# Two gated feed-forward blocks around an attention and state-space mixer

A Trainium2 kernel in Tile, and a series of changes to it. Each change is traced through the code, then its result is given.

The kernel runs one layer over 512 tokens of width 1024: a gated feed-forward, a mixer and a second gated feed-forward, each followed by a normalised residual update of the four `h` tiles. Most matmul operands are split into a high and a low F32R part, and `mm3` adds three products per term in PSUM banks drawn from the eight slots of tag `ps`. In each `ffn` the first `direct` hidden blocks use plain projections, and `pairs` computes the remaining ones with seven half-size products on operand sums from `input_sums`. PE and Pool issue in program order throughout, while ACT and DVE work may be reordered except in the opening block of `layer`. Data dependences and slots are tracked by Tile, and a tile's slot returns after its last access; generators in `Tables` are advanced between steps to interleave table work.

## The inputs

The reference program's inputs, by name, type and shape:

~~~text
x: float32 [1, 512, 1024]
ffn1_pre_g: float32 [1, 1024]
ffn1_w_gate: float32 [1, 1024, 2816]
ffn1_w_up: float32 [1, 1024, 2816]
ffn1_w_down: float32 [1, 2816, 1024]
ffn1_post_g: float32 [1, 1024]
mix_pre_g: float32 [1, 1024]
w_in: float32 [1, 1024, 2048]
lam_re: float32 [1, 32, 64]
lam_im: float32 [1, 32, 64]
log_dt: float32 [1, 32]
b_re: float32 [1, 32, 64, 16]
b_im: float32 [1, 32, 64, 16]
c_re: float32 [1, 32, 16, 64]
c_im: float32 [1, 32, 16, 64]
d_skip: float32 [1, 32, 16]
w_glu: float32 [1, 512, 512]
b_glu: float32 [1, 512]
attn_out_g: float32 [1, 512]
ssm_out_g: float32 [1, 512]
w_out: float32 [1, 1024, 1024]
mix_post_g: float32 [1, 1024]
ffn2_pre_g: float32 [1, 1024]
ffn2_w_gate: float32 [1, 1024, 2816]
ffn2_w_up: float32 [1, 1024, 2816]
ffn2_w_down: float32 [1, 2816, 1024]
ffn2_post_g: float32 [1, 1024]
~~~

## The kernel

This version passes the check below. Parts that the changes do not touch are left out, as marked.

~~~python
import math
from contextlib import ExitStack
import numpy as np
import concourse.bass as bass
import concourse.tile as tile
from concourse import mybir
F32 = mybir.dt.float32
F32R = mybir.dt.float32r
AF = mybir.ActivationFunctionType
OP = mybir.AluOpType
AX = mybir.AxisListType
PSUM = bass.MemoryType.PSUM
P = 128
S = 512
D = 1024
F = 2816
NF = F // P
NK = D // P
EPS = 1e-6
H = 256
class Core:
    def __init__(self, tc, ctx):
# ... lines 23 to 25 left out
        self.const = ctx.enter_context(tc.tile_pool(name="const", bufs=1))
        self.ps = ctx.enter_context(tc.tile_pool(name="ps", bufs=8, space=PSUM))
        self.wk = ctx.enter_context(tc.tile_pool(name="wk", bufs=1))
        self.wp = ctx.enter_context(tc.tile_pool(name="wp", bufs=4))
        self.ident = self.const.tile([P, P], F32, name="ident")
        self.h = [self.const.tile([P, D], F32, name=f"h{t}") for t in range(4)]
        self.xh = self.const.tile([P, NK, S], F32R, name="xh")
        self.xl = self.const.tile([P, NK, S], F32R, name="xl")
        self.mhalf = self.const.tile([P, 1], F32, name="mhalf")
# ... lines 35 to 37 left out
    def bank(self, name):
        self.n += 1
        return self.ps.tile([P, 512], F32, tag="ps", name=f"{name}_{self.n}")
    def small(self, name, w=1):
        self.n += 1
        return self.wk.tile([P, w], F32, tag=f"sm{w}", bufs=12 if w == 1 else 8, name=f"{name}_{self.n}")
    def rsqrt(self, ss, add):
        v, rs = self.small("v"), self.small("rs")
        if ss.shape[1] == 2:
            self.nc.vector.scalar_tensor_tensor(v, ss[:, 0:1], add, ss[:, 1:2], op0=OP.add, op1=OP.add)
        else:
            self.nc.vector.tensor_reduce(v, ss, AX.X, OP.add)
            self.nc.vector.tensor_scalar(v, v, add, None, op0=OP.add)
        self.nc.gpsimd.tensor_tensor(rs, v, self.mhalf, OP.pow)
        return rs
    def t512(self, name):
        self.n += 1
        return self.wk.tile([P, 512], F32, tag="t512", bufs=6, name=f"{name}_{self.n}")
    def gain(self, row, scale=None):
        nc = self.nc
        self.n += 1
        g = self.wk.tile([P, D], F32, tag="g", bufs=2, name=f"g_{self.n}")
        self.tc.keep_in_program_order(nc.sync.dma_start(g, row.partition_broadcast(P)))
        if scale is not None:
            nc.vector.tensor_scalar(g, g, scale, None, op0=OP.mult)
        return g
    def load(self, src, w=1024):
        self.n += 1
        raw = self.wp.tile([P, 1024], F32, tag="w0", bufs=3, name=f"w0_{self.n}")[:, :w]
        self.nc.sync.dma_start(raw, src)
        return raw
    def weight(self, src, w=1024, raw=None, pool=None, eng=None):
        nc = self.nc
        if raw is None:
            raw = self.load(src, w)
        self.n += 1
        hi, lo = ((pool or self.wp).tile([P, 1024], F32R, tag=f"w{i}", name=f"w{i}_{self.n}")[:, :w] for i in (1, 2))
        nc.scalar.activation(hi, raw, AF.Copy)
        (eng or nc.vector).tensor_tensor(lo, raw, hi.bitcast(F32), OP.subtract)
        return hi, lo
    def pre_norm(self, t, g, on_dve=False):
        nc = self.nc
        ss = self.small("ss", 2)
        xn = [self.t512("xn") for _ in range(2)]
        with self.tc.high_priority(PRIO):
            for q in range(2):
                src = self.h[t][:, 512 * q:512 * q + 512]
                if on_dve:
                    nc.vector.tensor_tensor_reduce(xn[q], src, src, 1.0, 0.0, OP.mult, OP.add, ss[:, q:q + 1])
                else:
                    nc.scalar.activation(xn[q], src, AF.Square, accum_out=ss[:, q:q + 1])
            rs = self.rsqrt(ss, D * EPS)
            for q in range(2):
                c = slice(512 * q, 512 * q + 512)
                nc.vector.scalar_tensor_tensor(xn[q], self.h[t][:, c], rs, g[q] if isinstance(g, list) else g[:, c],
                                               op0=OP.mult, op1=OP.mult)
        def transposes():
            with self.tc.high_priority(PRIO):
                for q in range(2):
                    self.turn(t, q, xn[q])
        return transposes
    def turn(self, t, q, xn):
        nc = self.nc
        pt = self.bank("tp")
        for j in range(4):
            nc.tensor.transpose(pt[:, j * P:(j + 1) * P], xn[:, j * P:(j + 1) * P], self.ident)
        p3 = pt.rearrange("p (k c) -> p k c", k=4)
        hi, lo = (x[:, 4 * q:4 * q + 4, t * P:(t + 1) * P] for x in (self.xh, self.xl))
        nc.scalar.activation(hi, p3, AF.Copy)
        nc.vector.tensor_tensor(lo, p3, hi.bitcast(F32), OP.subtract)
    def open_x(self, ctx, gcol):
        pool = ctx.enter_context(self.tc.tile_pool(name="xf", bufs=1, reuse_waits="tile"))
        self.xf = [pool.tile([P, NK, H], F32, name=f"xf{j}") for j in range(2)]
        self.gcol = gcol
    def turn_x(self, t, q, rows):
        nc = self.nc
        pt = self.bank("tp")
        for j in range(4):
            nc.tensor.transpose(pt[:, j * P:(j + 1) * P], rows[:, j * P:(j + 1) * P], self.ident)
        k = slice(4 * q, 4 * q + 4)
        f = self.xf[t // 2][:, k, t % 2 * P:t % 2 * P + P]
        nc.vector.tensor_tensor(f, pt.rearrange("p (k c) -> p k c", k=4),
                                self.gcol[:, k].unsqueeze(2).to_broadcast([P, 4, P]), OP.mult)
        nc.scalar.activation(self.xh[:, k, t * P:(t + 1) * P], f, AF.Copy)
    def low_x(self, t, q):
        k = slice(4 * q, 4 * q + 4)
        c = slice(t * P, (t + 1) * P)
        f = self.xf[t // 2][:, k, t % 2 * P:t % 2 * P + P]
        self.nc.vector.tensor_tensor(self.xl[:, k, c], f, self.xh[:, k, c].bitcast(F32), OP.subtract)
    def norm_x(self, t, on_dve=False):
        nc = self.nc
        ss = self.small("ss", 2)
        xn = [self.t512("xn") for _ in range(2)]
        with self.tc.high_priority(PRIO):
            for q in range(2):
                self.square(t, q, xn[q], ss, on_dve)
            rs = self.rsqrt(ss, D * EPS)
            for q in range(2):
                nc.scalar.activation(xn[q], self.h[t][:, 512 * q:512 * q + 512], AF.Copy, scale=rs)
        def transposes():
            with self.tc.high_priority(PRIO):
                for q in range(2):
                    self.turn_x(t, q, xn[q])
                    self.low_x(t, q)
        return transposes
    def square(self, t, q, junk, ss, on_dve):
        src = self.h[t][:, 512 * q:512 * q + 512]
        if on_dve:
            self.nc.vector.tensor_tensor_reduce(junk, src, src, 1.0, 0.0, OP.mult, OP.add, ss[:, q:q + 1])
        else:
            self.nc.scalar.activation(junk, src, AF.Square, accum_out=ss[:, q:q + 1])
    def late_norm(self, banks):
        nc = self.nc
        v = nc.vector
        diag = self.t512("diag")
        for t in range(2):
            v.tensor_scalar(diag[:, t * P:(t + 1) * P], self.ident, self.rs[t], None, op0=OP.mult)
        pb = banks[-1][:, H:]
        nc.tensor.matmul(pb, nc.const_aps.tensor(1.0, [P, P], F32), diag[:, :H], start=True, stop=True)
        rsb = self.t512("rsb")[:, :H]
        nc.scalar.activation(rsb, pb, AF.Copy)
        for b in banks:
            v.tensor_tensor(b[:, :H], b[:, :H], rsb, OP.mult)
        for q in range(2):
            k = slice(4 * q, 4 * q + 4)
            f = self.xf[0][:, k]
            v.tensor_tensor(f, f, rsb.unsqueeze(1).to_broadcast([P, 4, H]), OP.mult)
            nc.scalar.activation(self.xh[:, k, :H], f, AF.Copy)
            v.tensor_tensor(self.xl[:, k, :H], f, self.xh[:, k, :H].bitcast(F32), OP.subtract)
    def mm3(self, out, ah, al, bh, bl, first, last):
        nc = self.nc
        nc.tensor.matmul(out, ah, bh, start=first, stop=False)
        nc.tensor.matmul(out, ah, bl, start=False, stop=False)
        nc.tensor.matmul(out, al, bh, start=False, stop=last)
    def proj_T(self, units, out, cols, ks=range(NK)):
        hi, lo = units
        c0, c1 = cols
        for k in ks:
            self.mm3(out[:, c0:c1], hi[:, k * P:(k + 1) * P], lo[:, k * P:(k + 1) * P],
                     self.xh[:, k, c0:c1], self.xl[:, k, c0:c1], k == 0, k == NK - 1)
    def halves(self, units, hooks, by_part=False):
        for half in range(2):
            for i, (u, pb) in enumerate(units):
                if half == 0 and i == 0 and by_part:
                    pairs = ((u[0], self.xh), (u[0], self.xl), (u[1], self.xh))
                    for n, (a, b) in enumerate(pairs):
                        for k in range(NK):
                            self.nc.tensor.matmul(pb[:, :H], a[:, k * P:(k + 1) * P], b[:, k, :H],
                                                  start=n == 0 and k == 0, stop=n == 2 and k == NK - 1)
                else:
                    self.proj_T(u, pb, (half * H, half * H + H))
                if half == 0:
                    for f in hooks.get(i, ()):
                        f()
            if half == 0 and by_part:
                self.late_norm([pb for u, pb in units])
    def open_ffn(self, ctx, tab):
        def pool(name, c, bufs=1):
            self.n += 1
            return c.enter_context(self.tc.tile_pool(name=f"{name}_{self.n}", bufs=bufs, reuse_waits="tile"))
# ... lines 198 to 200 left out
        self.filler = None
        if tab is not None:
            self.filler = tab.steps(pool("tab", self.top), self.nc.vector)
        def drain():
            for _ in self.filler or ():
                pass
            self.filler = None
            self.top.close()
            self.top = ExitStack()
        def first():
            drain()
            self.late = pool("hidb", low).tile([P, NF - HALF_F, S], F32, name=f"late_{self.n}")
            self.sum = pool("sum", self.top)
        def second():
            drain()
            p = pool("split", self.top, 3)
            if tab is not None:
                self.filler = tab.rest(pool("rest", self.top), self.xsum, self.nc.vector)
            return p
        def third():
            drain()
            low.close()
            below.close()
            return pool("last", self.top, LAST)
        self.open_first, self.open_second, self.open_third = first, second, third
    def ring(self, tag, n, dt):
        base = 3 if tag == "w0" else 4
        i = self.turns[tag] = self.turns.get(tag, -1) + 1
        self.n += 1
        own = i % (base + n) < base
        return (self.wp if own else self.sum).tile([P, 1024], dt, tag=tag, bufs=base if own else n, name=f"{tag}_{self.n}")
    def parts(self, src):
        nc = self.nc
        hi, lo = self.ring("w1", 1, F32R), self.ring("w2", 1, F32R)
        nc.scalar.activation(hi, src, AF.Copy)
        nc.vector.tensor_tensor(lo, src, hi.bitcast(F32), OP.subtract)
        return hi, lo
    def input_sums(self):
        nc = self.nc
        v = nc.vector
        self.n += 1
        tt = [self.xsum.tile([P, 2, 4, H], F32R, tag=f"t{i}", name=f"t{i}_{self.n}") for i in (1, 2, 4)]
        tt = [(t[:, 0], t[:, 1]) for t in tt]
        x = (self.xh, self.xl)
        moving = {1: (*x, 0, 0), 2: (*x, 4, 0), 3: (*x, 4, H), 7: (*x, 0, H),
                  5: (*tt[0], 0, 0), 6: (*tt[1], 0, 0), 4: (*tt[2], 0, 0)}
        if self.xf is not None:
            (b11, b21), (b12, b22) = ((f[:, 0:4], f[:, 4:8]) for f in self.xf)
            self.xf = None
            def parts(f, hi, lo):
                nc.scalar.activation(hi, f, AF.Copy)
                v.tensor_tensor(lo, f, hi.bitcast(F32), OP.subtract)
            v.tensor_tensor(b22, b22, b12, OP.subtract)
            v.tensor_tensor(b12, b12, b11, OP.subtract)
            parts(b12, *tt[0])
            v.tensor_tensor(b11, b22, b11, OP.add)
            parts(b11, *tt[1])
            v.tensor_tensor(b21, b21, b11, OP.subtract)
            parts(b21, *tt[2])
            return lambda: parts(b22, x[0][:, 0:4, H:], x[1][:, 0:4, H:]), moving
        def at(x, a, b, r):
            return x[:, 4 * a + 2 * r:4 * a + 2 * r + 2, H * b:H * b + H]
        def whole(a, b, r):
            f = self.t512("b").rearrange("p (k c) -> p k c", k=2)
            v.tensor_tensor(f, at(self.xh, a, b, r).bitcast(F32), at(self.xl, a, b, r).bitcast(F32), OP.add)
            return f
        def sub(f, g, hi, lo):
            v.tensor_tensor(f, f, g, OP.subtract)
            nc.scalar.activation(hi, f, AF.Copy)
            v.tensor_tensor(lo, f, hi.bitcast(F32), OP.subtract)
        for r in range(2):
            t1, t2, t4 = ([x[:, 2 * r:2 * r + 2] for x in t] for t in tt)
            b11, b12 = whole(0, 0, r), whole(0, 1, r)
            sub(b12, b11, *t1)
            b22 = whole(1, 1, r)
            sub(b22, b12, *t2)
            b21 = whole(1, 0, r)
            sub(b21, b22, *t4)
        def third():
            for r in range(2):
                b22, b12 = whole(1, 1, r), whole(0, 1, r)
                sub(b22, b12, at(self.xh, 0, 1, r), at(self.xl, 0, 1, r))
        return third, moving
    def weight_sums(self, raws, spare):
# ... lines 285 to 291 left out
        for d, (ra, rb), s1 in zip(w, raws, spare):
            self.n += 1
            x = [self.sum.tile([P, 512], F32R, tag=f"s1{j}", bufs=2, name=f"s1{j}_{self.n}") for j in "hl"]
# ... lines 295 to 298 left out
        for d, (ra, rb), s1 in zip(w, raws, spare):
            v.tensor_tensor(rb[:, p], ra[:, p], rb[:, p], OP.subtract)
            v.tensor_tensor(ra[:, p], s1, ra[:, p], OP.subtract)
            v.tensor_tensor(ra[:, r], ra[:, r], ra[:, p], OP.subtract)
            c = self.parts(ra)
# ... lines 304 to 308 left out
    def pairs(self, wgu, f0, hidden, sums, done):
# ... lines 310 to 312 left out
        lo, hi = slice(0, H), slice(H, 512)
        banks = [[self.bank(n) for n in ("c11", "c21", "c12", "p5")] for m in range(2)]
        for m in range(2):
            for i in (1, 2):
                nc.tensor.matmul(banks[m][i][:, lo], self.xh[:, 0, :P], self.xh[:, 0, lo], start=True, stop=True)
        third, x = sums
        for fa in range(f0, NF, 2):
# ... lines 320 to 327 left out
            def product(m, i, out, first, last):
                ah, al, ka = w[m][i]
                bh, bl, kb, c = x[i]
                for k in range(4):
                    s = slice((ka + k) * P, (ka + k + 1) * P)
                    t = slice(c, c + H)
                    for n, (l, r) in enumerate(((ah, bh), (ah, bl), (al, bh))):
                        nc.tensor.matmul(out, l[:, s], r[:, kb + k, t], start=first and k == 0 and n == 0,
                                         stop=last and k == 3 and n == 2, skip_group_check=True)
            p5, c22 = [None, None], [None, None]
            for i in (1, 5, 6, 2, 7, 3, 4):
                for m in range(2):
                    c11, c21, c12, tmp = (b[:, lo] for b in banks[m])
                    product(m, i, {1: c11, 2: c11, 5: tmp, 3: c12}.get(i, c21), i in (1, 5), i in (5, 2, 3, 4))
                    with self.tc.high_priority(PRIO):
                        if i == 1:
                            nc.scalar.activation(c21, c11, AF.Copy)
                        elif i == 5:
                            p5[m] = self.t512("p5")[:, lo]
                            nc.scalar.activation(p5[m], tmp, AF.Copy)
                        elif i == 6:
                            v.tensor_tensor(c12, c21, p5[m], OP.add)
                        elif i == 7:
                            c22[m] = self.t512("c22")[:, lo]
                            v.tensor_tensor(c22[m], c21, p5[m], OP.add)
                if i in (2, 7, 3, 4):
                    f, h = {2: (0, 0), 7: (1, 1), 3: (0, 1), 4: (1, 0)}[i]
                    src = c22 if i == 7 else [banks[m][{2: 0, 3: 2, 4: 1}[i]][:, lo] for m in range(2)]
                    done(fa + f, h, *src)
    def ffn(self, wgu, wd, gains, tail, hooks, first, direct, store=None):
        nc = self.nc
        hidden, gpost, pools, sums = [], [], [], []
        def evac(f, pg, pu):
            sg = self.t512("sg")
            h = self.hid.tile([P, S], F32, name=f"h{f}_{self.n}", tag=f"h{f}")
            nc.scalar.activation(sg, pg, AF.Silu)
            nc.vector.tensor_tensor(h, sg, pu, OP.mult)
            hidden.append(h)
            if f == 3:
                gpost.extend(gains())
            for _ in range(STEPS.get(f, 0)):
                next(self.filler or iter(()), None)
            if f == max(1, direct - 4):
                sums.append(self.input_sums())
            if f == direct - 2:
                self.open_first()
        NS = 2
        us = [(u, self.bank("gu")) for u in first]
        self.halves(us, hooks, self.xf is not None)
        for f in range(NS):
            evac(f, us[2 * f][1], us[2 * f + 1][1])
        for f in range(NS, direct):
            ug, uu = self.weight(wgu[f, 0]), self.weight(wgu[f, 1])
            pg, pu = self.bank("pg"), self.bank("pu")
            self.proj_T(ug, pg, (0, S))
            self.proj_T(uu, pu, (0, S))
            evac(f, pg, pu)
        hidden.extend(self.hid.tile([P, S], F32, name=f"h{f}_{self.n}", tag=f"h{f}") for f in range(direct, HALF_F))
        hidden.extend(self.late[:, f] for f in range(NF - HALF_F))
        def done(f, half, pg, pu):
            sg = self.t512("sg")[:, :H]
            c = slice(half * H, half * H + H)
            nc.scalar.activation(sg, pg, AF.Silu)
            nc.vector.tensor_tensor(hidden[f][:, c], sg, pu, OP.mult)
        self.pairs(wgu, direct, hidden, sums[0], done)
        pools.append(self.open_second())
        def split(k, pool, bufs):
            hi, lo = (pool.tile([P, S], F32R, tag=f"s{j}", bufs=bufs, name=f"s{j}_{self.n}") for j in "hl")
            nc.scalar.activation(hi, hidden[k], AF.Copy)
            nc.vector.tensor_tensor(lo, hidden[k], hi.bitcast(F32), OP.subtract)
            return hi, lo
        def mm(t, d, k, a, w):
            c = slice(d * 512, (d + 1) * 512)
            self.mm3(acc[t][d], a[0][:, t * P:(t + 1) * P], a[1][:, t * P:(t + 1) * P], w[0][:, c], w[1][:, c],
                     k == order[0], k == order[-1])
        order = [*range(HALF_F, NF), *range(HALF_F)]
        acc = [[self.bank("d") for d in range(2)] for t in range(4)]
        held = []
        for i, k in enumerate(order):
            if i == NF - HALF_F:
                pools.append(self.open_third())
            last = i >= NF - LAST
            a = split(k, pools[-1], 3 if len(pools) == 1 else LAST + 2)
            w = self.weight(wd[k], pool=pools[-1] if last else None)
            if last:
                held.append((k, a, w))
                continue
            for t in range(4):
                for d in range(2):
                    mm(t, d, k, a, w)
            for _ in range({0: 3, 1: 2}.get(i, 1)):
                next(self.filler or iter(()), None)
        def finish(t):
            ss = self.small("ssp", 2)
            f = [self.t512("fd") for d in range(2)]
            for d in range(2):
                for k, a, w in held:
                    mm(t, d, k, a, w)
                with self.tc.high_priority(PRIO):
                    nc.scalar.activation(self.t512("junk"), acc[t][d], AF.Square, accum_out=ss[:, d:d + 1])
                    nc.vector.scalar_tensor_tensor(f[d], acc[t][d], 16.0, gpost[0][:, 512 * d:512 * d + 512],
                                                   op0=OP.mult, op1=OP.mult)
            with self.tc.high_priority(PRIO):
                rs = self.rsqrt(ss, D * EPS)
                for d in range(2):
                    c = slice(512 * d, 512 * d + 512)
                    nc.vector.scalar_tensor_tensor(self.h[t][:, c], f[d], rs, self.h[t][:, c], op0=OP.mult, op1=OP.add)
                    if store is not None and (d == 1 or t == 3):
                        c = c if t == 3 else slice(0, D)
                        nc.sync.dma_start(store[t * P:(t + 1) * P, c], self.h[t][:, c])
        left = []
        for t in range(4):
            finish(t)
            f = tail(t) if tail is not None else None
            if f is not None:
                left.append(f)
            if t in (1, 2) and left:
# ... lines 445 to 447 left out
LAST = 5
DIRECT1 = 8
STEPS = {1: 1, 2: 1, 3: 2, 4: 2, 5: 4}
DIRECT2 = 4
PRIO = 400
HALF_F = 11
def lay_gate_up(wg, wu):
    def one(w):
        return w.reshape(NK, P, NF, P).transpose(2, 1, 0, 3).reshape(NF, P, NK * P)
    return np.ascontiguousarray(np.stack([one(wg), one(wu)], axis=1))
DRAM = bass.MemoryType.DRAM
E32 = float(np.float32(math.e))
EDEL = math.log(math.e) - math.log(E32)
MAGIC = 12582912.0
# ... lines 462 to 464 left out
PIF = 3.1415925
def cmul(eng, ore, oim, ar, ai, br, bi, t1, t2):
    eng.tensor_tensor(t1, ar, br, OP.mult)
    eng.tensor_tensor(t2, ai, bi, OP.mult)
    eng.tensor_tensor(ore, t1, t2, OP.subtract)
    eng.tensor_tensor(t1, ar, bi, OP.mult)
    eng.tensor_tensor(t2, ai, br, OP.mult)
    eng.tensor_tensor(oim, t1, t2, OP.add)
class Tables:
    def __init__(self, core, ctx, lam, bpad, bturn, cpad, dcol, i32):
        self.core, self.nc = core, core.nc
        self.lam, self.bpad, self.bturn, self.cpad, self.dcol, self.i32 = lam, bpad, bturn, cpad, dcol, i32
        dp = ctx.enter_context(core.tc.tile_pool(name="tabdram", bufs=1, space=DRAM))
        self.si = [dp.tile([4, P, 512], F32, name=f"si{j}") for j in range(2)]
        self.ca = [dp.tile([4, P, 512], F32, name=f"ca{j}") for j in range(2)]
        self.e = [dp.tile([4, P, 512], F32, name=f"e{j}") for j in range(2)]
        self.m = dp.tile([4, P, 224], F32, name="m")
        self.w = dp.tile([2, 4, 16 * P], F32, name="win")
        self.sm = core.const.tile([P, 16, 22], F32, name="ssm_small")
        self.ns = 0
    def s16(self):
        self.ns += 1
        return self.sm[:, :, self.ns - 1]
    def powe(self, x):
        nc = self.nc
        y, c = self.s16(), self.tmp
        nc.gpsimd.tensor_tensor(y, self.ebase, x, OP.pow)
        nc.vector.tensor_scalar(c, x, EDEL, 1.0, op0=OP.mult, op1=OP.add)
        nc.vector.tensor_tensor(y, y, c, OP.mult)
        return y
    def scalars(self, pool):
# ... lines 496 to 499 left out
        pk = pool.tile([P, 48], F32, name="lam")
# ... lines 501 to 542 left out
    def steps(self, pool, vec):
        nc, core = self.nc, self.core
        self.scalars(pool)
        def bc(a, *n):
            a = a.unsqueeze(2) if len(n) == 1 else a
            return a.to_broadcast([P, 16, n[0]])
        win = pool.tile([P, 2, 4, 16], F32, name="win")
        wt = [pool.tile([P, 16], F32, name=f"wt{j}") for j in range(2)]
        vec.tensor_copy(win[:, 0, 3], self.fr)
        vec.tensor_copy(win[:, 1, 3], self.fi)
        for s in (2, 1, 0):
            cmul(vec, win[:, 0, s], win[:, 1, s], self.ar, self.ai, win[:, 0, s + 1], win[:, 1, s + 1], *wt)
        yield
        ab = [pool.tile([P, 16, 32], F32, name=f"ab{j}") for j in range(2)]
        t1, t2 = (pool.tile([P, 512], F32, name=f"tt{j}").rearrange("p (c x) -> p c x", c=16) for j in range(2))
        b0 = [pool.tile([P, 16, 32], F32, name=f"b0{j}") for j in range(2)]
        for j in range(2):
            core.tc.keep_in_program_order(nc.sync.dma_start(b0[j].rearrange("p c x -> p (c x)"), self.bpad[j]))
        cx = [pool.tile([P, 16, 5, 32], F32, name=f"cx{j}") for j in range(2)]
        for j in range(2):
            core.tc.keep_in_program_order(nc.sync.dma_start(cx[j][:, :, 0], self.cpad[j].rearrange("p (c x) -> p c x", c=16)))
        cmul(vec, ab[0], ab[1], bc(self.fr, 32), bc(self.fi, 32), b0[0], b0[1], t1, t2)
        vec.tensor_scalar(cx[1][:, :, 0], cx[1][:, :, 0], -1.0, None, op0=OP.mult)
        yield
        for s in range(4):
            a_r, a_i = bc(self.ar, 32), bc(self.ai, 32)
            re, mi = cx[0][:, :, s], cx[1][:, :, s]
            vec.tensor_tensor(t1, re, a_r, OP.mult)
            vec.tensor_tensor(t2, mi, a_i, OP.mult)
            vec.tensor_tensor(cx[0][:, :, s + 1], t1, t2, OP.add)
            vec.tensor_tensor(t1, mi, a_r, OP.mult)
            vec.tensor_tensor(t2, re, a_i, OP.mult)
            vec.tensor_tensor(cx[1][:, :, s + 1], t1, t2, OP.subtract)
            yield
        dc = pool.tile([P, 4], F32, name="dcol")
        core.tc.keep_in_program_order(nc.sync.dma_start(dc, self.dcol))
        i32 = pool.tile([P, 32], F32, name="i32")
        core.tc.keep_in_program_order(nc.sync.dma_start(i32, self.i32))
        pt = core.bank("si")
        nc.tensor.transpose(pt[:, :P], win.rearrange("p j s c -> p (j s c)"), core.ident)
        ws = core.t512("ws")[:, :P]
        nc.scalar.activation(ws, pt[:, :P], AF.Copy)
        nc.sync.dma_start(self.w.rearrange("j s (c x) -> (j s c) x", c=16), ws)
        for q in range(4):
            mst = pool.tile([P, 224], F32, name=f"mst{q}")
            nc.vector.memset(mst, 0.0)
            pm = core.bank("m")
            for j in range(2):
                for c in range(4):
                    nc.tensor.matmul(pm[32 * c:32 * c + 32, :P], ab[j][:, 4 * q + c],
                                     cx[j][:, 4 * q + c, 0:4].rearrange("p a b -> p (a b)"),
                                     start=j == 0, stop=j == 1)
# ... lines 595 to 598 left out
                nc.sync.dma_start(self.ca[j][q].rearrange("p (c x) -> p c x", c=4),
                                    cx[j][:, 4 * q:4 * q + 4, 1:5].rearrange("p c a b -> p c (a b)"))
            yield
    def rest(self, pool, wide, vec):
        nc, core = self.nc, self.core
        tt = wide.tile([P, 2, 512], F32, tag="t4", name="ett")
        tt = [tt[:, j] for j in range(2)]
        et = [wide.tile([P, 16, P], F32, tag=f"t{j + 1}", name=f"e{j}") for j in range(2)]
        vec.tensor_copy(et[0][:, :, 0], self.u4r)
        vec.tensor_copy(et[1][:, :, 0], self.u4i)
        n = 1
        while n < P:
            for lo in range(0, n, 32):
                m = min(32, n - lo)
                s1, s2 = (t[:, :16 * m].rearrange("p (c x) -> p c x", c=16) for t in tt)
                cmul(vec, et[0][:, :, n + lo:n + lo + m], et[1][:, :, n + lo:n + lo + m],
                     et[0][:, :, lo:lo + m], et[1][:, :, lo:lo + m],
                     et[0][:, :, n - 1:n].to_broadcast([P, 16, m]), et[1][:, :, n - 1:n].to_broadcast([P, 16, m]), s1, s2)
                yield
            n *= 2
        for q in range(4):
            for j in range(2):
                nc.sync.dma_start(self.e[j][q].rearrange("p (c x) -> p c x", c=4), et[j][:, 4 * q:4 * q + 4])
        for q in range(4):
            f, b = ([pool.tile([P, 512], F32, tag=f"{n}{j}", name=f"{n}{j}_{q}") for j in range(2)] for n in "fb")
            c = slice(512 * q, 512 * q + 512)
            for j in range(2):
                for s in range(4):
                    nc.sync.dma_start(f[j][32 * s:32 * s + 32], self.w[j, s:s + 1, c].partition_broadcast(32))
                nc.sync.dma_start(b[j], self.bturn[j, :, c])
            t = [pool.tile([P, 512], F32, tag=f"st{j}", name=f"st{j}_{q}") for j in range(2)]
            st = [core.t512("st") for j in range(2)]
            cmul(vec, *st, *f, *b, *t)
            for j in range(2):
                nc.sync.dma_start(self.si[j][q], st[j])
            yield
PRIO_A = 5000
ORDER = """k0a X0 q0 X1 k0b v0 Y0 v1 S0 X2 v2 v3 S1 T0 Y1 k1a X3 k1b q1 P0 T1 q2a S2 Y2 S3 q2b P1 T2 k2 P2
T3 Y3 S4 S5 q3a q3b k3a k3b T4 P3 G0 S6 T5 S7 P4 G1 A0 T6 P5 G2 A1 P6 T7 G3 P7 A3 A2"""
def mixer(core, tab, wq, wv, ws, woa, woz, wg, cols, rmat, gpost, tail, hooks, ahead):
    nc, tc = core.nc, core.tc
    ctxl, ctxa, ctxb = ExitStack(), ExitStack(), ExitStack()
    DP = ctxl.enter_context(tc.tile_pool(name="mixd", bufs=1, space=DRAM))
    L = ctxl.enter_context(tc.tile_pool(name="mixl", bufs=1, reuse_waits="tile"))
    A = ctxa.enter_context(tc.tile_pool(name="mixa", bufs=1, reuse_waits="tile"))
    v = nc.vector
    cc = L.tile([P, 12], F32, name="cols")
    nc.sync.dma_start(cc, cols)
    ga, gz, bg = cc[:, 0:4], cc[:, 4:8], cc[:, 8:12]
    hb = L.tile([P, 4], F32, name="hb")
    v.tensor_scalar(hb, bg, 0.5, None, op0=OP.mult)
    rm = A.tile([P, 512], F32, name="rm")
    nc.sync.dma_start(rm, rmat)
    ones = L.tile([P, 1], F32, name="ones")
    v.memset(ones, 1.0)
    mh4 = L.tile([P, 4], F32, name="mh4")
    v.memset(mh4, -0.5)
    qs = L.tile([P, 4], F32, name="qs")
# ... lines 657 to 659 left out
    sd = DP.tile([4, P, 4, P], F32, name="sd")
    yd = DP.tile([4, P, 4, P], F32, name="yd")
    u4 = [A.tile([P, 4, P], F32, name=f"u4_{q}") for q in range(4)]
    quad = lambda name: core.t512(name).rearrange("p (c j) -> p c j", c=4)
    us = [(core.weight(ws[q]), core.bank("s")) for q in range(4)]
    core.halves(us, hooks)
    for q, (u, pb) in enumerate(us):
        sp = quad("sperm")
        nc.scalar.activation(sp, pb.rearrange("p (j t) -> p t j", t=4), AF.Copy)
        nc.sync.dma_start(sd[q], sp)
        for t in range(4):
            nc.sync.dma_start(u4[q][32 * t:32 * t + 32], sd[q].rearrange("(c r) t j -> t r c j", c=4)[t])
    qk = {}
    kl = [A.tile([P, S], F32R, name=f"kl{e}") for e in range(2)]
    for e in range(2):
        v.memset(kl[e][64 - 64 * e:128 - 64 * e].bitcast(F32), 0.0)
    def project(j, m, part):
        if part != "b":
            qk[j] = core.weight(wq[j, m]), core.bank("qk")
        u, pb = qk[j]
        core.proj_T(u, pb, (0, S), {"a": range(4), "b": range(4, 8)}.get(part, range(8)))
        if part == "a":
            return
        with tc.high_priority(PRIO_A):
            stack(j, m, pb)
    def stack(j, m, pb):
        for e in range(2):
            own, other = slice(64 * e, 64 * e + 64), slice(64 - 64 * e, 128 - 64 * e)
            t = qk[j, e] = A.tile([P, S], F32R, tag=f"qk{j}{e}", name=f"qk{j}{m}{e}")
            if j == 0:
                g = qs[own, m:m + 1]
                nc.scalar.activation(t[own], pb[own], AF.Copy, scale=g)
                v.scalar_tensor_tensor(t[other], pb[own], g, t[own].bitcast(F32), op0=OP.mult, op1=OP.subtract)
            else:
                nc.scalar.activation(t[own], pb[own], AF.Copy)
                nc.scalar.activation(t[other], pb[own], AF.Copy)
                v.tensor_tensor(kl[e][own], pb[own], t[own].bitcast(F32), OP.subtract)
    vn = [A.tile([P, 8, P], F32R, name=f"vn{t}") for t in range(4)]
# ... lines 698 to 713 left out
    at = [L.tile([P, S], F32, name=f"at{m}") for m in range(4)]
    asum = L.tile([P, S], F32, name="asum")
# ... lines 716 to 718 left out
    def scores(hd):
# ... lines 720 to 722 left out
        sp = sps[hd] = A.tile([P, 1280], F32, tag="sp", bufs=2, name=f"sp{hd}")
# ... lines 724 to 739 left out
    def transposed(hd):
        sp = sps[hd]
        hi, lo = pts[hd] = [A.tile([P, 1280], F32R, tag=f"pt{j}", name=f"pt{j}{hd}") for j in range(2)]
# ... lines 743 to 770 left out
    yt = [L.tile([P, 4, P], F32, name=f"yt{q}") for q in range(4)]
    st = {}
    def state(q):
        def ld(src, tag):
            t = A.tile([P, 4, P], F32, tag=tag, bufs=2 if tag[:2] == "si" else 1, name=f"{tag}{q}")
            nc.sync.dma_start(t.rearrange("p a b -> p (a b)"), src)
            return t
# ... lines 778 to 793 left out
        hr, hi = (A.tile([P, 4, P], F32, tag=f"h{i}", name=f"h{i}_{q}") for i in range(2))
# ... lines 795 to 805 left out
        tm = A.tile([P, 4, P], F32, tag="tm", name=f"tm{q}")
# ... lines 807 to 827 left out
    def split(src, gain, k):
        hi, lo = core.xh[:, k], core.xl[:, k]
        nc.scalar.activation(hi, src, AF.Copy, scale=gain)
        v.scalar_tensor_tensor(lo, src, gain, hi.bitcast(F32), op0=OP.mult, op1=OP.subtract)
    wgs, pu = [], []
    def glu(m):
        if m == 0:
            wgs.extend(core.weight(wg[i]) for i in range(2))
            for q in range(4):
                src = yt[q].rearrange("p t j -> p (t j)")
                nc.scalar.activation(core.xh[:, 4 + q], src, AF.Copy)
                v.tensor_tensor(core.xl[:, 4 + q], src, core.xh.bitcast(F32)[:, 4 + q], OP.subtract)
        pu.append(core.bank("u"))
        for q in range(4):
            whi, wlo = wgs[q // 2]
            c = (q % 2) * 512 + m * P
            core.mm3(pu[m], whi[:, c:c + P], wlo[:, c:c + P], core.xh[:, 4 + q], core.xl[:, 4 + q], q == 0, q == 3)
    order = ORDER
    ops = dict(v=project_v, X=state, Y=read, S=scores, T=transposed, P=weigh, G=glu,
               A=lambda m: split(at[m], ga[:, m:m + 1], m))
# ... lines 848 to 856 left out
    def token_scale(sums, mul, add):
        pb = core.bank("ss")
        for t in range(4):
            nc.tensor.matmul(pb[:, t:t + 1], sums[:, t * P:(t + 1) * P], ones, start=True, stop=True)
        vv, rs = core.small("vv", 4), core.small("rs4", 4)
        v.tensor_scalar(vv, pb[:, :4], mul, add, op0=OP.mult, op1=OP.add)
        nc.gpsimd.tensor_tensor(rs, vv, mh4, OP.pow)
        return rs
    ctxa.close()
    B = ctxb.enter_context(tc.tile_pool(name="mixb", bufs=1, reuse_waits="tile"))
    zsum = B.tile([P, S], F32, name="zsum")
    for m in range(4):
        th = B.tile([P, 4, P], F32, tag="th", bufs=2, name=f"th{m}")
        nc.scalar.activation(th.rearrange("p t j -> p (t j)"), pu[m], AF.Tanh, bias=hb[:, m:m + 1], scale=0.25)
        zn = B.tile([P, S], F32, tag="zn", bufs=2, name=f"zn{m}")
# ... lines 872 to 879 left out
    mt = [B.tile([P, D], F32, name=f"mt{t}") for t in range(4)]
    zp = ctxb.enter_context(tc.tile_pool(name="wz", bufs=4, reuse_waits="tile"))
# ... lines 882 to 900 left out
    def finish(t):
        with tc.high_priority(PRIO):
            ss = core.small("ssm", 2)
            for d in range(2):
                nc.scalar.activation(core.t512("junk"), mt[t][:, d * 512:(d + 1) * 512], AF.Square, accum_out=ss[:, d:d + 1])
            rs = core.rsqrt(ss, D * EPS)
            for d in range(2):
                c = slice(d * 512, (d + 1) * 512)
                v.tensor_tensor(mt[t][:, c], mt[t][:, c], gpost[:, c], OP.mult)
                v.scalar_tensor_tensor(core.h[t][:, c], mt[t][:, c], rs, core.h[t][:, c], op0=OP.mult, op1=OP.add)
        return tail(t)
# ... lines 912 to 930 left out
def lay_cols(w):
    k, m = w.shape
    return np.ascontiguousarray(w.reshape(k // P, P, m // P, P).transpose(2, 1, 0, 3).reshape(m // P, P, k))
def lay_rows(w, n):
    k, m = w.shape
    return np.ascontiguousarray(w.reshape(k // (P * n), n, P, m).transpose(0, 2, 1, 3).reshape(k // (P * n), P, n * m))
def lay_pair(x):
    return x.reshape(16, 2, 64).transpose(1, 2, 0).reshape(P, 16)
def lay_pad(x):
    y = np.zeros((2, 64, 16, 2, 16), x.dtype)
    z = x.reshape(16, 2, 64, 16)
    for g in range(2):
        y[g, :, :, g] = z[:, g].transpose(1, 0, 2)
    return y.reshape(P, 512)
def _lay(i):
# ... lines 946 to 956 left out
    out["i32"] = np.tile(np.eye(32, dtype=np.float32), (4, 1))
# ... lines 958 to 961 left out
    out["bturn"] = np.tile(turn, (1, 4, 1))
# ... lines 963 to 972 left out
WARM = (19, 3, 6)
def layer(tc, ctx, a, out):
    nc = tc.nc
    c = Core(tc, ctx)
    sx = ExitStack()
    one = nc.const_aps.tensor(1.0, [P, 256], mybir.dt.bfloat16)
    gains = a["gains"]
    nc.sync.dma_start(c.h[0], a["x"][:P])
    nc.sync.dma_start(c.ident, a["ident"])
    gcol = c.const.tile([P, NK], F32, name="gcol")
# ... lines 983 to 988 left out
    tab = Tables(c, ctx, a["lam"], a["bpad"], a["bturn"], a["cpad"], a["dcol"], a["i32"])
    warm = c.bank("warm")
    c.open_x(sx, gcol)
    def warm_up(n):
        for _ in range(n):
            nc.tensor.matmul(warm[:, :256], one[:, :P], one, start=True, stop=True)
    with tc.manual_schedule(engines={mybir.EngineType.DVE, mybir.EngineType.Activation}):
        warm_up(WARM[0])
# ... lines 997 to 1001 left out
        w0 = [c.wp.tile([P, 1024], F32R, tag=f"w{i}", name=f"first{i}") for i in (1, 2)]
        col = lambda q: slice(512 * q, 512 * q + 512)
        for q in range(2):
            nc.scalar.activation(w0[0][:, col(q)], raws[0][:, col(q)], AF.Copy)
        for q in range(2):
            for t in range(2):
                c.low_x(t, q)
        for q in range(2):
            nc.vector.tensor_tensor(w0[1][:, col(q)], raws[0][:, col(q)], w0[0][:, col(q)].bitcast(F32), OP.subtract)
        first = [w0, c.weight(None, raw=raws[1])]
        left = [c.norm_x(2)]
        first.append(c.weight(None, raw=raws[2]))
        left.append(c.norm_x(3, on_dve=True))
        first.append(c.weight(None, raw=raws[3]))
        c.rs = []
        for t in range(2):
            ss = c.small("ss", 2)
            for q in range(2):
                c.square(t, q, warm, ss, False)
            c.rs.append(c.rsqrt(ss, D * EPS))
    gn = []
    def load_gains():
        gn.append(c.gain(gains[2], 32.0))
        return [c.gain(gains[1])]
    with ExitStack() as s:
        c.open_ffn(s, tab)
        left = c.ffn(a["wgu1"], a["wd1"], load_gains, lambda t: c.pre_norm(t, gn[0]), {1: left[:1], 2: left[1:]},
                     first, DIRECT1)
    sx.close()
    gp, gn = c.gain(gains[3], 32.0), c.gain(gains[4], 32.0)
    first = []
    left = mixer(c, tab, *(a[n] for n in ("wq", "wv", "ws", "woa", "woz", "wg", "cols", "rmat")), gp,
                 lambda t: c.pre_norm(t, gn), {0: left[:1], 2: left[1:]},
                 lambda: first.extend(c.weight(a["wgu2"][f, j]) for f in range(2) for j in range(2)))
    with ExitStack() as s:
        c.open_ffn(s, None)
        c.ffn(a["wgu2"], a["wd2"], lambda: [c.gain(gains[5])], None, {0: left[:1], 2: left[1:]}, first, DIRECT2, out)
def kernel(**inputs):
    import concourse.bacc as _bacc
    from concourse.bass_utils import run_bass_kernel_spmd as _run
    arrays = _lay(inputs)
    nc = _bacc.Bacc("TRN2", target_bir_lowering=False, num_devices=1, dynamic_dma_scratch_size=1024)
    aps = {n: nc.dram_tensor("in_" + n, x.shape, mybir.dt.from_np(x.dtype), kind="ExternalInput").ap()
           for n, x in arrays.items()}
    out = nc.dram_tensor("out_h", (S, D), F32, kind="ExternalOutput").ap()
    with tile.TileContext(nc, schedule_with_timeline_sim=True) as tc, tc.manual_schedule(engines={mybir.EngineType.PE, mybir.EngineType.Pool}), ExitStack() as ctx:
        layer(tc, ctx, aps, out)
    r = _run(nc, [{"in_" + n: x for n, x in arrays.items()}], core_ids=[0])
    return r.results[0]["out_h"].reshape(1, S, D)
~~~

## The check

Each version is built for the chip and then run in the instruction-level simulator with its race detector on. The run must end, and the outputs must be finite and agree with the reference within bounds. A version can fail by a data race (a PSUM bank conflict among them), a semaphore race, a deadlock, NaN or inf, wrong values, a read of memory that it has not written, or a refusal by the build. The simulator fills memory that was never written with NaN and refuses most reads of bytes that still belong to an earlier tile. Tile gives a tile its slot at its first write; tiles of one tag take their slots in the order in which the code first writes them, while other ready work may be reordered; a deadlock over slots is found when the kernel is built.

## Change 1, to the kernel above

~~~diff
--- before.py
+++ after.py
@@ -367,7 +367,7 @@
                 gpost.extend(gains())
             for _ in range(STEPS.get(f, 0)):
                 next(self.filler or iter(()), None)
-            if f == max(1, direct - 4):
+            if f == max(1, direct - (4 if self.xf is not None else 3)):
                 sums.append(self.input_sums())
             if f == direct - 2:
                 self.open_first()
~~~

In `evac`, the test that triggers `input_sums` now compares `f` with `direct - 4` while `self.xf` is not None and with `direct - 3` otherwise. Two things are to be checked: whether the test, evaluated afresh at each `f`, selects exactly one `input_sums` call per `ffn`, and whether every tile of tags `t1`, `t2` and `t4` in `self.xsum` can get its slot without blocking the reads in `pairs`.

In the first `ffn` `direct` is 8. At f = 4 `self.xf` is set, 8 - 4 matches, and `input_sums` executes `self.xf = None`. At f = 5 the test reads that None, 8 - 3 matches, and `input_sums` runs a second time through `whole` and `sub`. In the second `ffn`, `max(1, 4 - 3)` selects f = 1 alone. The first `ffn` makes two calls.

`pool(name, c, bufs=1)` gives `t1`, `t2` and `t4` one slot each. `pairs` takes `sums[0]`, so the first call's tiles are held until products 5, 6 and 4 of the last `fa`. The second call's `nc.scalar.activation(hi, f, AF.Copy)` waits for those slots. Its `b12`, `b22` and `b21` of both `r` await the copies and hold all six `t512` slots.

The `sg` of f = 6 comes behind them, so `pg` and `pu` of f = 6 and 7 keep four `ps` slots; `c21` and `c12` of both `m` keep the other four. Product 1 gets no `c11`, and PE, in program order, never reaches product 5. The circle is closed.

Verdict: it deadlocks.

Result: the version deadlocked.

~~~text
DeadlockException: Deadlock detected!
Tile t1_81_962 (needed by I-970, InstActivation from kernel.py::269) is waiting for a slot of tag 't1' of pool 'xsum_30' (bufs=1); all of that tag's slots are held by t1_67_810.
Tile t2_81_963 (needed by I-975, InstActivation from kernel.py::269) is waiting for a slot of tag 't2' of pool 'xsum_30' (bufs=1); all of that tag's slots are held by t2_67_811.
Tile t4_81_964 (needed by I-980, InstActivation from kernel.py::269) is waiting for a slot of tag 't4' of pool 'xsum_30' (bufs=1); all of that tag's slots are held by t4_67_812.
Tile w0_166_1636 (needed by I-1637, InstDMACopy from kernel.py::324) is waiting for a slot of tag 'w0' of pool 'sum_98' (bufs=2); all of that tag's slots are held by w0_117_1160, w0_140_1396.
[cut]
~~~

## Change 2, to the kernel above

~~~diff
--- before.py
+++ after.py
@@ -367,7 +367,7 @@
                 gpost.extend(gains())
             for _ in range(STEPS.get(f, 0)):
                 next(self.filler or iter(()), None)
-            if f == max(1, direct - 4):
+            if f == max(1, direct - (4 if self.xf is not None else 3)):
                 sums.append(self.input_sums())
             if f == direct - 2:
                 self.open_first()
@@ -1017,7 +1017,7 @@
         for t in range(2):
             ss = c.small("ss", 2)
             for q in range(2):
-                c.square(t, q, warm, ss, False)
+                c.square(t, q, c.t512("junk"), ss, False)
             c.rs.append(c.rsqrt(ss, D * EPS))
     gn = []
     def load_gains():
~~~

The `input_sums` trigger in `evac` now subtracts 4 or 3 from `direct` depending on `self.xf`, and the late squares in `layer` write `t512` tiles instead of `warm`. Two things are to be checked: whether the six `t512` slots cover the `junk` tiles beside the `xn` tiles still held, and whether the trigger fires at exactly one `f` in each `ffn`.

`norm_x(2)` and `norm_x(3, on_dve=True)` hold two `xn` tiles each until the closures in `left` transpose them, which is four of six `t512` slots. Each `junk` tile is written by one Square and read by nothing, so its slot returns when that Square ends. Four `junk` tiles pass through the two free slots, and this place holds.

The trigger is evaluated at every `f`. With `direct` = 8 it matches f = 4 while `self.xf` is set. `input_sums` then sets `self.xf = None`, so f = 5 matches 8 - 3 and a second call runs.

`t1`, `t2` and `t4` have one slot each, held for `pairs`, which reads `sums[0]`. The second call's copies in `sub` wait, and its six unfinished `b` tiles fill `t512`. The `sg` of f = 6 gets no slot, so `pg` and `pu` of f = 6 and 7 stay in `ps` beside two `c21` and two `c12`: eight of eight. Product 1 cannot take `c11`, PE stops in order before product 5, and the first `t1` is never released.

Verdict: it deadlocks.

Result: the version deadlocked.

~~~text
DeadlockException: Deadlock detected!
Tile t1_85_966 (needed by I-974, InstActivation from kernel.py::269) is waiting for a slot of tag 't1' of pool 'xsum_34' (bufs=1); all of that tag's slots are held by t1_71_814.
Tile t2_85_967 (needed by I-979, InstActivation from kernel.py::269) is waiting for a slot of tag 't2' of pool 'xsum_34' (bufs=1); all of that tag's slots are held by t2_71_815.
Tile t4_85_968 (needed by I-984, InstActivation from kernel.py::269) is waiting for a slot of tag 't4' of pool 'xsum_34' (bufs=1); all of that tag's slots are held by t4_71_816.
Tile w0_170_1640 (needed by I-1641, InstDMACopy from kernel.py::324) is waiting for a slot of tag 'w0' of pool 'sum_102' (bufs=2); all of that tag's slots are held by w0_121_1164, w0_144_1400.
[cut]
~~~

## Change 3, to the kernel above

~~~diff
--- before.py
+++ after.py
@@ -152,10 +152,10 @@
         diag = self.t512("diag")
         for t in range(2):
             v.tensor_scalar(diag[:, t * P:(t + 1) * P], self.ident, self.rs[t], None, op0=OP.mult)
-        pb = banks[-1][:, H:]
-        nc.tensor.matmul(pb, nc.const_aps.tensor(1.0, [P, P], F32), diag[:, :H], start=True, stop=True)
+        pb = self.bank("rs")
+        nc.tensor.matmul(pb[:, :H], nc.const_aps.tensor(1.0, [P, P], F32), diag[:, :H], start=True, stop=True)
         rsb = self.t512("rsb")[:, :H]
-        nc.scalar.activation(rsb, pb, AF.Copy)
+        nc.scalar.activation(rsb, pb[:, :H], AF.Copy)
         for b in banks:
             v.tensor_tensor(b[:, :H], b[:, :H], rsb, OP.mult)
         for q in range(2):
@@ -1017,7 +1017,7 @@
         for t in range(2):
             ss = c.small("ss", 2)
             for q in range(2):
-                c.square(t, q, warm, ss, False)
+                c.square(t, q, c.t512("junk"), ss, False)
             c.rs.append(c.rsqrt(ss, D * EPS))
     gn = []
     def load_gains():
~~~

`late_norm` now puts its broadcast matmul in a bank of its own instead of the upper half of `banks[-1]`, and the late squares in `layer` write `t512` tiles instead of `warm`. Two things are to be checked: whether the `rs` bank gets one of the eight `ps` slots at its place in PE order, and whether the `junk` tiles get `t512` slots while `xn` tiles are held.

PE issues in program order. In half 0 of `halves` it writes four `gu` banks, with two `tp` banks after unit 1 and two after unit 2, and then reaches the `rs` matmul. `warm`, if it is still held, and the `gu` banks take five of eight `ps` slots. Each of those `tp` banks has one reader, the multiply in `turn_x` into `self.xf[1]`, which waits for nothing in `late_norm`. The other three slots therefore turn over and `rs` gets one. The matmul writes `pb[:, :H]` from both written blocks of `diag`, and the ACT copy reads exactly those 256 columns, after which `rs` is free. Half 1 asks for no new bank.

The closures in `left` hold two `xn` tiles for t = 2 and two for t = 3, so two `t512` slots remain. Each of the four `junk` tiles is written by one Square and never read, so its slot returns when that Square ends. The sums go to `ss` through `accum_out`. The transposes that read `xn` stand before the `rs` matmul on PE, so `diag` and `rsb` get slots too.

Verdict: it passes the check.

Result: the version passed the check.

## Change 4, to the kernel above

~~~diff
--- before.py
+++ after.py
@@ -415,7 +415,7 @@
             for t in range(4):
                 for d in range(2):
                     mm(t, d, k, a, w)
-            for _ in range({0: 3, 1: 2}.get(i, 1)):
+            for _ in range({0: 4, 1: 2}.get(i, 1)):
                 next(self.filler or iter(()), None)
         def finish(t):
             ss = self.small("ssp", 2)
@@ -611,9 +611,11 @@
             for lo in range(0, n, 32):
                 m = min(32, n - lo)
                 s1, s2 = (t[:, :16 * m].rearrange("p (c x) -> p c x", c=16) for t in tt)
-                cmul(vec, et[0][:, :, n + lo:n + lo + m], et[1][:, :, n + lo:n + lo + m],
-                     et[0][:, :, lo:lo + m], et[1][:, :, lo:lo + m],
-                     et[0][:, :, n - 1:n].to_broadcast([P, 16, m]), et[1][:, :, n - 1:n].to_broadcast([P, 16, m]), s1, s2)
+                with core.tc.high_priority(PRIO):
+                    cmul(vec, et[0][:, :, n + lo:n + lo + m], et[1][:, :, n + lo:n + lo + m],
+                         et[0][:, :, lo:lo + m], et[1][:, :, lo:lo + m],
+                         et[0][:, :, n - 1:n].to_broadcast([P, 16, m]), et[1][:, :, n - 1:n].to_broadcast([P, 16, m]),
+                         s1, s2)
                 yield
             n *= 2
         for q in range(4):
~~~

The down-projection loop now advances the filler four times at `i == 0` instead of three, and the `cmul` calls building `et` in `Tables.rest` run under `high_priority(PRIO)`. Two things are to be checked: whether each raised `cmul` still follows the writes of the `et` columns it reads, and whether `et` and `ett` take the `t1`, `t2` and `t4` slots only after the last reads in `pairs`.

The two `vec.tensor_copy` calls write column 0 of `et` without raised priority. Each `cmul` reads columns below `n`, written by those copies or by earlier `cmul` calls, all on DVE. These reads and the reuse of `s1` and `s2` are tracked dependences, and priority only chooses among ready instructions. The `with` closes before `yield`, so no caller's work is raised. The doubling loop yields 8 times and the `q` loop 4 times. Advances of 4, 2 and six times 1 consume all twelve by i = 7, before `open_third` at i = 11.

`et` uses tags `t1` and `t2`, `ett` uses `t4`, each with the one slot that `input_sums` filled. Those tiles are released after products 5, 6 and 4 of `fa` = 20. The first write of `et` is the unraised copy, which waits for that release. The first write of `ett` is inside a `cmul` that reads `et`, so it cannot come earlier, and it waits for product 4 as well. Nothing in `pairs` reads `et` or `ett`, so these waits close no circle.

Verdict: it passes the check.

Result: the version passed the check.

## Change 5, on top of change 3

~~~diff
--- before.py
+++ after.py
@@ -1017,7 +1017,7 @@
         for t in range(2):
             ss = c.small("ss", 2)
             for q in range(2):
-                c.square(t, q, c.t512("junk"), ss, False)
+                c.square(t, q, warm, ss, False)
             c.rs.append(c.rsqrt(ss, D * EPS))
     gn = []
     def load_gains():
~~~

The late squares in `layer` write their unused elementwise result to `warm` again instead of to `t512` tiles, while `late_norm` keeps its separate `rs` bank. Two things are to be checked: whether the Square writes to `warm` are ordered after the `warm_up` matmuls on that bank, and whether the `rs` bank finds a free `ps` slot beside `warm`, the `gu` banks and the `tp` banks.

`warm_up` writes `warm[:, :256]` on PE, and `c.square(t, q, warm, ss, False)` writes all 512 fp32 columns on ACT, four times. After these Squares `layer` touches `warm` no more. The writes to one tile are tracked, so the first Square waits for the last `warm_up` matmul, and the matmuls need nothing from the Squares. That dependence also keeps PE and ACT off the bank at the same time, which the Trainium skill (PSUM — Partial Sum Buffer) calls a collision. Nothing reads `warm`; the sums leave through `accum_out`.

The `rs` matmul reads `diag`, which DVE builds from `self.rs[t]`, and those values come from the same Squares. When that matmul can run, `warm` has had its last access. Even while `warm` is held, it and four `gu` banks fill five of eight `ps` slots. The four `tp` banks of t = 2 and 3 each return after the multiply in `turn_x`, which reads nothing from `late_norm`. `rs` takes a slot and returns it after the copy into `rsb`.

Verdict: it passes the check.

Result: the version passed the check.

## Change 6, on top of change 5

~~~diff
--- before.py
+++ after.py
@@ -367,7 +367,7 @@
                 gpost.extend(gains())
             for _ in range(STEPS.get(f, 0)):
                 next(self.filler or iter(()), None)
-            if f == max(1, direct - 4):
+            if f == max(1, direct - (4 if self.xf is not None else 3)):
                 sums.append(self.input_sums())
             if f == direct - 2:
                 self.open_first()
~~~

The `f` at which `evac` calls `input_sums` now depends on `self.xf`: `direct - 4` when it is not None, `direct - 3` when it is. Two things are to be checked: whether the slots of `t1`, `t2` and `t4` in `self.xsum` and of `t512` can serve all tiles `input_sums` writes before `pairs`, and whether the condition holds for a single `f` in each `ffn`.

One call of `input_sums` writes one tile each of `t1`, `t2` and `t4`. With `self.xf` set it uses no `t512` tile; with None it writes eight `b` tiles. The two `b11` end at their subtraction, and the other six last until the copies in `sub` and the low-part subtractions. Each sum tag has one slot, and `pairs` reads `sums[0]` up to the last `fa`. The slots therefore serve exactly one call before `pairs`.

In the first `ffn` `direct` is 8. f = 4 matches 8 - 4, the call executes `self.xf = None`, and f = 5 then matches 8 - 3. Two calls are made; the second `ffn` makes one, at f = 1.

The second call's copies wait for `t1`, `t2` and `t4`, and six `b` tiles fill `t512`. `sg` of f = 6 waits behind them, so four `pg` and `pu` banks stay beside two `c21` and two `c12`, all eight `ps` slots. Product 1 waits for `c11`, PE keeps its order, and products 5, 6 and 4 never release the first tiles.

Verdict: it deadlocks.

Result: the version deadlocked.

~~~text
DeadlockException: Deadlock detected!
Tile t1_82_963 (needed by I-971, InstActivation from kernel.py::269) is waiting for a slot of tag 't1' of pool 'xsum_30' (bufs=1); all of that tag's slots are held by t1_68_811.
Tile t2_82_964 (needed by I-976, InstActivation from kernel.py::269) is waiting for a slot of tag 't2' of pool 'xsum_30' (bufs=1); all of that tag's slots are held by t2_68_812.
Tile t4_82_965 (needed by I-981, InstActivation from kernel.py::269) is waiting for a slot of tag 't4' of pool 'xsum_30' (bufs=1); all of that tag's slots are held by t4_68_813.
Tile w0_167_1637 (needed by I-1638, InstDMACopy from kernel.py::324) is waiting for a slot of tag 'w0' of pool 'sum_99' (bufs=2); all of that tag's slots are held by w0_118_1161, w0_141_1397.
[cut]
~~~
